# A change to a kernel

A Trainium2 kernel in Tile. Each change is traced through the code before it is run; then its result is given, and at the end why.

## The inputs

From the reference program:

~~~python
D_MODEL = 1024
BATCH = 1
SEQ = 128
DEPTH = 2
DEC_BATCH = 1
DEC_SEQ = 1024
PAST_LEN = 128
GRID_W = 64
F32 = jnp.float32
MLA_HEADS = 8
QK_NOPE = 64
QK_ROPE = 32
QK_HEAD = QK_NOPE + QK_ROPE
V_HEAD = 64
Q_RANK = 256
KV_RANK = 128
ROPE_THETA = 10000.0
Q_BLOCK = 128
SSD_HEADS = 4
SSD_HEAD_DIM = 64
SSD_INNER = SSD_HEADS * SSD_HEAD_DIM
SSD_GROUPS = 2
SSD_STATE = 64
SSD_CONV = 5
SSD_CHUNK = 128
CM_CH = 256
CM_WIDTH = 31
D_FF = -(-8 * D_MODEL // (3 * 256)) * 256
N_MOD = 6
MLA_IN = Q_RANK + KV_RANK + QK_ROPE
SSD_XBC = SSD_INNER + 2 * SSD_GROUPS * SSD_STATE
SSD_IN = SSD_INNER + SSD_XBC + 2 * SSD_HEADS
CM_IN = 2 * CM_CH
OFF_SSD = MLA_IN
OFF_CM = MLA_IN + SSD_IN
IN_WIDTH = OFF_CM + CM_IN
MIX_WIDTH = MLA_HEADS * V_HEAD + SSD_INNER + CM_CH
kernel_name = 'hybrid_mla_ssd_conformer_dit_step'
_first_inputs = setup_inputs
_narrow_inputs = setup_inputs
~~~

The reference program's inputs, by name, type and shape:

~~~text
x_prompt: float32 [1, 128, 1024]
x_sample: float32 [1, 1024, 1024]
c: float32 [1, 1024]
cache_ckv: float32 [1, 2, 128, 128]
cache_krope: float32 [1, 2, 128, 32]
state_ssd: float32 [1, 2, 2, 4, 64, 64]
c_ctx: float32 [1024]
w_ada: float32 [2, 1024, 6144]
b_ada: float32 [2, 6144]
g_mix: float32 [2, 1024]
w_in: float32 [2, 1024, 1704]
g_q: float32 [2, 256]
w_uq: float32 [2, 256, 768]
g_kv: float32 [2, 128]
w_ukv: float32 [2, 128, 1024]
ssd_conv_w: float32 [2, 5, 512]
ssd_conv_b: float32 [2, 512]
ssd_dt_bias: float32 [2, 2, 4]
ssd_a_log: float32 [2, 2, 4]
ssd_d: float32 [2, 2, 4]
ssd_norm_g: float32 [2, 256]
cm_conv_w: float32 [2, 31, 256]
cm_conv_b: float32 [2, 256]
cm_ln_g: float32 [2, 256]
cm_ln_b: float32 [2, 256]
w_out: float32 [2, 1024, 1024]
g_ffn: float32 [2, 1024]
w_gate: float32 [2, 1024, 2816]
w_up: float32 [2, 1024, 2816]
w_down: float32 [2, 2816, 1024]
g_final: float32 [1024]
~~~

## The kernel

This version passes the check below. Parts that the changes do not touch are left out, as marked.

~~~python
from itertools import chain as chain_
import numpy as np
import concourse.bass as bass
import concourse.tile as tile
from concourse import mybir
F32 = mybir.dt.float32
F32R = mybir.dt.float32r
I32 = mybir.dt.int32
AF = mybir.ActivationFunctionType
ALU = mybir.AluOpType
AX = mybir.AxisListType
L = 2
D = 1024
KD = 8
TP = 128
TS = 1024
T = TP + TS
CH = 384
NC3 = 3
FF = 2816
NF = FF // 128
NH = 8
NPAIR = 4
SCALE = 96 ** -0.5
RSQRT_MAGIC = float(0x5F3759DF)
XP = 2
XW = TP + TS + 3 * XP
CPD = 15
CW = TP + TS + 3 * CPD
CO = CW - 2 * CPD
PAR = {}
# ... lines 32 to 36 left out
NPAR = _o
ROW = {"dtb": 0, "alog": 8, "dd": 16, "gq": 24, "gkv": 280}
NROW = 408
CST = {n: 128 * i for i, n in enumerate(("ident", "LE", "GE", "GT", "LT"))}
NCST = 5 * 128 + 2
def segs(c):
    return [(0, TP, 0), (TP, CH, 1)] if c == 0 else [(0, CH, 1)]
def build(tc, nc, ap, dbg=None):
    V, S, G, PE, Q = nc.vector, nc.scalar, nc.gpsimd, nc.tensor, nc.sync
    PSUM = bass.MemoryType.PSUM
    def pool(name, side="left", space=None, bufs=1):
        kw = {"space": space} if space is not None else {"side": side, "reuse_waits": "tile"}
        return tc.alloc_tile_pool(name=name, bufs=bufs, **kw)
    def dump(name, t):
        if dbg and name in dbg:
            Q.dma_start(ap["dbg_" + name], t)
    ps = pool("ps", space=PSUM)
    dram = pool("dram", space=bass.MemoryType.DRAM)
    const = pool("const")
    sm = pool("sm")
    wp = pool("wp")
    hl_pool = pool("hl")
    def bank(tag):
        n = {"A": 5, "T": 2, "V": 1}[tag]
        return ps.tile([128, 512], F32, tag=tag, name="ps" + tag, bufs=n)
    def add_to(eng, out, a, b):
        eng.tensor_tensor(out, a, b, ALU.add)
    def lo_part(eng, out, x, hi):
        eng.tensor_tensor(out, x, hi.bitcast(F32), ALU.subtract)
    def copy(out, x):
        S.activation(out, x, AF.Copy)
    def load_w(src, eng=None, pool_=None, name=""):
        n = src.free_size() if not isinstance(src.free_size, int) else src.free_size
        st = wp.tile([128, 1024], F32, tag="ws", name="ws", bufs=3)
        Q.dma_start(st[:, :n], src)
        if pool_ is None:
            wh = wp.tile([128, 1024], F32R, tag="wh", name="wh", bufs=4)
            wl = wp.tile([128, 1024], F32R, tag="wl", name="wl", bufs=4)
        else:
            wh = pool_.tile([128, n], F32R, name="wh" + name)
            wl = pool_.tile([128, n], F32R, name="wl" + name)
# ... lines 78 to 80 left out
    def mm3(out, terms):
        n = len(terms)
        for i, (sh, sl, mh, ml) in enumerate(terms):
            PE.matmul(out, sh, mh, start=i == 0, stop=False)
            PE.matmul(out, sh, ml, start=False, stop=False)
            PE.matmul(out, sl, mh, start=False, stop=i == n - 1)
    def hl_tile(name, dt=F32R):
        return hl_pool.tile([128, KD * CH], dt, tag="hl", name=name, bufs=6)
    def hl_chunk(name):
        return hl_tile(name).rearrange("p (k t) -> p k t", k=KD)
    cst = const.tile([128, NCST], F32, name="cst")
    par = const.tile([128, NPAR], F32, name="par")
    rows = const.tile([128, NROW], F32, name="rows")
    rt = const.tile([128, 2, 9, 32], F32, name="rt")
    gtlt = const.tile([128, 256], F32R, name="gtlt")
    ones = const.tile([128, 128], F32, name="ones")
    cond = const.tile([128, KD, 32], F32, name="cond")
    modT = [const.tile([128, 48, 2], F32, name=f"mod{l}") for l in range(L)]
    amod = [const.tile([128, 2, KD, 2], F32, name=f"am{l}") for l in range(L)]
    cin = const.tile([128, KD, 2], F32, name="cin")
# ... lines 101 to 108 left out
    msk = cst[:, NCST - 2:NCST]
    M_in = (cst[:, CST["LE"]:CST["LE"] + 128], cst[:, CST["GE"]:CST["GE"] + 128])
    M_st = (cst[:, CST["GT"]:CST["GT"] + 128], cst[:, CST["LT"]:CST["LT"] + 128])
    M_sr = (gtlt[:, 0:128], gtlt[:, 128:256])
    def P(name, i):
        return par[:, PAR[name] + i:PAR[name] + i + 1]
    def small(w, tag, bufs=2):
        return sm.tile([128, w], F32, tag=tag, name=tag, bufs=bufs)
    def rsqrt(v, w):
        y = small(w, "ry")
        t = small(w, "rt")
        V.tensor_scalar(y.bitcast(I32), v.bitcast(I32), -0.5, RSQRT_MAGIC, ALU.mult, ALU.add)
        for _ in range(3):
            V.scalar_tensor_tensor(t, y, -0.5, y, ALU.mult, ALU.mult)
            V.tensor_mul(t, t, v)
            V.scalar_tensor_tensor(y, t, 1.5, y, ALU.add, ALU.mult)
        return y
    def spread(r, dg, tag):
        dg = dg.rearrange("p (a b) -> p a b", a=3)
        V.tensor_mul(dg, ident.unsqueeze(1).to_broadcast([128, 3, 128]),
                     r.unsqueeze(2).to_broadcast([128, 3, 128]))
        b = bank(tag)
        PE.matmul(b[:, :CH], ones, dg.rearrange("p a b -> p (a b)"), start=True, stop=True)
        return b
    KO = (0, 4, 1, 5, 2, 6, 3, 7)
    def adas(rounds, stage=None, ahead=2):
        stage = stage or wp
        steps = [(l, r, q, k) for l, r in rounds for q in range(4) for k in range(0, KD, 2)]
        loads = []
        m = None
        for n in range(len(steps) + ahead):
            if n < len(steps):
                l, r, q, k = steps[n]
                loads.append(stage.tile([128, 1024], F32, tag="ws", name="ws", bufs=ahead + 1))
                Q.dma_start(loads[-1], ap["w_ada"][l, r, q, k // 2])
            if n >= ahead:
                l, r, q, k = steps[n - ahead]
                st = loads.pop(0)
                if k == 0:
                    m = sm.tile([128, 128], F32, tag="ms", name="ms", bufs=2)
                b = bank("A")
                for kk in range(2):
                    for j in range(4):
                        o = 512 * kk + 128 * j
                        PE.matmul(b[32 * j:32 * j + 32, :128], cond[:, k + kk, :], st[:, o:o + 128],
                                  start=kk == 0, stop=kk == 1)
                if k:
                    add_to(V, m, b[:, :128], m)
                else:
                    copy(m, b[:, :128])
                if k == KD - 2:
                    ada_end(l, r, q, m)
            yield
    def ada_end(l, r, q, m):
        b = bank("T")
        PE.transpose(b[:, :128], m, ident)
        src = b[:, :128].rearrange("p (j c) -> p j c", j=4)[:, :, 0:2]
        bias = par[:, PAR["b_ada"] + 48 * l + 16 * r:PAR["b_ada"] + 48 * l + 16 * r + 16]
        bias = bias.rearrange("p (j q) -> p j q", j=4)[:, :, q].unsqueeze(2).to_broadcast([128, 4, 2])
        dst = modT[l][:, 16 * r:16 * r + 16, :].rearrange("p (j q) c -> p j q c", j=4)[:, :, q]
        V.tensor_add(dst, src, bias)
        for which, rr, base, nm in ((0, 0, 8, "g_mix"), (1, 2, 32, "g_ffn")):
            if r == rr:
                g = par[:, PAR[nm] + 8 * l:PAR[nm] + 8 * l + 8].rearrange("p (j q) -> p j q", j=2)
                g = g[:, :, q].unsqueeze(2).to_broadcast([128, 2, 2])
                V.scalar_tensor_tensor(amod[l][:, which].rearrange("p (j q) c -> p j q c", j=2)[:, :, q],
                                       modT[l][:, base:base + 8, :].rearrange("p (j q) c -> p j q c", j=2)[:, :, q],
                                       1.0, g, ALU.add, ALU.mult)
    def drain(g):
        for _ in g:
            pass
    def ntile(p, tag, bufs):
        return p.tile([128, CH], F32, tag=tag, name=tag, bufs=bufs)
    def norm_r(x, p, sqs=None):
        if sqs is None:
            acc = [ntile(p, "na", 2), ntile(p, "na", 2)]
            for k in range(KD):
                sq = acc[k] if k < 2 else ntile(p, "nq", 1)
                S.activation(sq, x[:, k, :], AF.Square)
                if k >= 2:
                    add_to(V, acc[k % 2], sq, acc[k % 2])
        else:
            sq = [sqs[:, k] for k in range(KD)]
            for k in range(KD):
                S.activation(sq[k], x[:, k, :], AF.Square)
                if 0 < k < KD - 2:
                    add_to(G, sq[0], sq[k], sq[0])
            acc = [sq[0], sq[-2], sq[-1]]
        b = bank("V")
# ... lines 198 to 203 left out
        V.reduce_sum(v, b[:, 0:3 * n].rearrange("p (t j) -> p t j", t=3), axis=AX.X)
        V.tensor_scalar(v, v, 1.0 / D, 1e-6, ALU.mult, ALU.add)
        tag, n = ("nr", 1) if sqs is None else ("nu", 2)
        rb = spread(rsqrt(v, 3), ntile(p, tag, n), "T")
# ... lines 208 to 212 left out
    def norm_mod(x, c, l, which, p, rs=None):
        rs = rs or norm_r(x, p)
        sh = 0 if which == 0 else 24
        hh, hl = hl_chunk("hh"), hl_chunk("hl")
        for n, k in enumerate(KO):
            u = ntile(p, "nu", 2)
            if n % 2:
                G.tensor_tensor(u, x[:, k, :], rs, ALU.mult)
            for a, b, s in segs(c):
                av = amod[l][:, which, k, s:s + 1]
                sv = modT[l][:, sh + k, s:s + 1]
                if n % 2:
                    S.activation(hh[:, k, a:b], u[:, a:b], AF.Identity, bias=sv, scale=av)
                    G.tensor_scalar(u[:, a:b], u[:, a:b], av, sv, ALU.mult, ALU.add)
                    V.tensor_sub(hl[:, k, a:b], u[:, a:b], hh[:, k, a:b].bitcast(F32))
                else:
                    V.scalar_tensor_tensor(u[:, a:b], x[:, k, a:b], av, rs[:, a:b], ALU.mult, ALU.mult)
                    S.activation(hh[:, k, a:b], u[:, a:b], AF.Identity, bias=sv)
                    V.scalar_tensor_tensor(hl[:, k, a:b], u[:, a:b], sv, hh[:, k, a:b].bitcast(F32),
                                           ALU.add, ALU.subtract)
        return hh, hl
    def x_pools():
        ps_ = [pool("nrm", side="right")]
        X = [None] * NC3
        for c in (2, 1, 0):
            ps_.append(pool(f"x{c}", side="right"))
            X[c] = ps_[-1].tile([128, KD, CH], F32, name=f"x{c}")
        return X, ps_
    def release(ps_):
        for p in reversed(ps_):
            p.release()
    X, xps = x_pools()
    np_ = xps[0]
    def load_gw(l):
        return [load_w(ap["w_fm"][l, 4 + m], (V, G)[m % 2]) for m in range(4)]
    sp = pool("sp")
    first = adas([(0, 0)], sp, 6)
    for _ in range(4):
        next(first)
# ... lines 252 to 259 left out
    xs_dram = [dram.tile([128, KD, CH], F32, name=f"xsave{c}") for c in range(NC3)]
    H = [norm_mod(X[c], c, 0, 0, np_, rs if c == 0 else None) for c in range(NC3)]
    sp.release()
    for l in range(L):
        Q.dma_start(rows, ap["rows"][l].partition_broadcast(128))
        z_dram = dram.tile([128, 9, 256], F32, name=f"z{l}")
        m_dram = [{k: dram.tile([128, n, CH], F32, name=f"mixed{l}_{c}_{k}")
                   for k, n in ((0, 2), (2, 1), (3, 1), (4, 2), (6, 2))} for c in range(NC3)]
        release(xps)
        def h_terms(c, w):
            hh, hl = H[c]
            return [(w[0][:, 128 * k:128 * k + 128], w[1][:, 128 * k:128 * k + 128], hh[:, k], hl[:, k])
                    for k in KO]
        r4 = pool("r4")
        def r4t(name):
            return r4.tile([128, CW], F32, tag="r4", name=name, bufs=5)
        w0p = pool("w0p")
        NZ = 264
# ... lines 278 to 280 left out
        wz = [load_w(ap[n][l], pool_=w0p, name=n) for n in ("w_za", "w_zb", "w_zc")]
        xc = [r4t(f"raw{m}") for m in range(4)]
        for m in range(4):
            for a in (0, XP + TP, XW - XP):
                V.memset(xc[m][:, a:a + XP], 0.0)
        dtr = sm.tile([128, 2, 9, 4], F32, tag="dtr", name="dtr", bufs=1)
        dtb = rows[:, 0:8].rearrange("p (d h) -> p d h", d=2)
        for c in range(NC3):
# ... lines 289 to 295 left out
            for t in range(3 * c, 3 * c + 3):
                b0 = bank("A")
                o = 128 * (t % 3)
                mm3(b0[:, :NZ], [(hh[:, k, o:o + 128], hl[:, k, o:o + 128],
                                  wz[k // 3][0][:, NZ * (k % 3):NZ * (k % 3) + NZ],
                                  wz[k // 3][1][:, NZ * (k % 3):NZ * (k % 3) + NZ]) for k in range(KD)])
                zs = w0p.tile([128, 256], F32, tag="zs", name="zs", bufs=2)
                S.activation(zs, b0[:, :256], AF.Silu)
# ... lines 304 to 306 left out
            for m in range(4):
                wx = 20 * l + 5 * m
                r2 = w0p.tile([128, CH + XP], F32, tag="xt", name="xt", bufs=2)
                V.tensor_scalar(r2[:, :b - a], xc[m][:, a:b], P("xw", wx), P("xb", 4 * l + m), ALU.mult, ALU.add)
                for t in range(1, 5):
                    V.scalar_tensor_tensor(r2[:, :b - a], xc[m][:, a + t:b + t], P("xw", wx + t), r2[:, :b - a],
                                           ALU.mult, ALU.add)
                S.activation(xc[m][:, a:b], r2[:, :b - a], AF.Silu)
        w0p.release()
        w1p = pool("w1p")
        def tmp(w, tag, bufs, dt=F32):
            return w1p.tile([128, w], dt, tag=tag, name=tag, bufs=bufs)
        tmp(512, "mv", 3, F32R)
        tmp(512, "E", 4)
        def xcol(t):
            return 128 * t + (XP if t else 0)
        def st_(name, w=72, dt=F32):
            return w1p.tile([128, w], dt, name=name)
        x0 = dtr.rearrange("p d c h -> p (d c h)")
        sp1, sp2, dt = tmp(256, "y", 2), tmp(256, "y", 2), st_("dt")
        ax, e1, q1, s2 = sp1[:, 0:72], sp1[:, 72:144], sp1[:, 144:216], sp2[:, 0:72]
        V.scalar_tensor_tensor(ax, x0, -1.0, x0, ALU.mult, ALU.max)
        S.activation(e1, ax, AF.Exp, scale=-1.0)
        V.tensor_scalar_add(ax, e1, 2.0)
        V.reciprocal(ax, ax)
# ... lines 332 to 334 left out
        for n in (15, 13, 11, 9, 7, 5, 3):
            V.scalar_tensor_tensor(q1, q1, 1.0 / n, s2, ALU.add, ALU.mult)
        V.scalar_tensor_tensor(q1, q1, 1.0, e1, ALU.add, ALU.mult)
        V.tensor_scalar_max(dt, x0, 0.0)
        V.scalar_tensor_tensor(dt, q1, 2.0, dt, ALU.mult, ALU.add)
        ea, da = st_("ea", 8), st_("da")
        dah, dal = st_("dah", 72, F32R), st_("dal", 72, F32R)
        S.activation(ea, rows[:, 8:16], AF.Exp)
        def v4(x):
            return x.rearrange("p (d c h) -> p d c h", d=2, c=9)
        V.tensor_scalar_mul(ea, ea, -1.0)
        V.tensor_mul(v4(da), v4(dt), ea.rearrange("p (d h) -> p d h", d=2).unsqueeze(2).to_broadcast([128, 2, 9, 4]))
        copy(dah, da)
        V.tensor_sub(dal, da, dah.bitcast(F32))
        b0, b1 = bank("T"), bank("T")
        for i, m in enumerate(M_in + M_st):
            d = i % 2
            PE.matmul(b0[:, 36 * i:36 * i + 36], m, da[:, 36 * d:36 * d + 36], start=True, stop=True)
        for g in range(2):
            PE.matmul(b1[64 * g:64 * g + 64, :36].rearrange("p (d c h) -> p d c h", d=2, c=9), ones[:, 0:64],
                      v4(da)[:, :, :, 2 * g:2 * g + 2], start=True, stop=True)
        ex, dtot, wd = st_("ex", 144), st_("dtot", 36), st_("wd")
        S.activation(ex, b0[:, :144], AF.Exp)
        S.activation(dtot, b1[:, :36], AF.Exp)
        V.tensor_mul(wd, dt, ex[:, 72:144])
        dtv = dtot.rearrange("p (d c h) -> p d c h", d=2, c=9)
        if l == 0:
            dump("dt", dt)
        xst = w1p.tile([128, 9, 256], F32, name="xst")
        Hin = w1p.tile([128, 8, 2, 128], F32, name="Hin")
# ... lines 365 to 369 left out
        def ssd_states():
            for c in range(9):
                b0 = bank("T")
                for m in range(3):
                    PE.transpose(b0[:, 128 * m:128 * m + 128], xc[m][:, xcol(c):xcol(c) + 128], ident)
                copy(xst[:, c], b0[:, :256])
                bt = tmp(128, "bt", 3)
                copy(bt, b0[:, 256:384])
                xw = tmp(512, "of", 2).rearrange("p (d h q) -> p d h q", d=2, h=4)
                G.tensor_tensor(xw, xst[:, c].rearrange("p (h q) -> p h q", h=4).unsqueeze(1).to_broadcast([128, 2, 4, 64]),
                                v4(wd)[:, :, c, :].unsqueeze(3).to_broadcast([128, 2, 4, 64]), ALU.mult)
                b0 = bank("T")
                for g in range(2):
                    PE.matmul(b0[64 * g:64 * g + 64, :256].rearrange("p (d h q) -> p d h q", d=2, h=2),
                              bt[:, 64 * g:64 + 64 * g], xw[:, :, 2 * g:2 * g + 2, :], start=True, stop=True)
                if c == 0:
                    fin = tmp(256, "y", 2)
                    copy(fin, b0[:, :256])
                    Q.dma_start(ap["new_ssd"][l], fin)
                    yield
                    continue
                if c < 8:
                    for h in range(2):
                        V.scalar_tensor_tensor(Hin[:, c, 0, 64 * h:64 * h + 64], Hin[:, c - 1, 0, 64 * h:64 * h + 64],
                                               dtv[:, 0, c, h:h + 1], b0[:, 64 * h:64 * h + 64], ALU.mult, ALU.add)
                if c > 1:
                    copy(Hin[:, c - 2, 1], b0[:, 128:256])
                if c < 8:
                    yield
            for c in range(8, 1, -1):
                for h in range(2):
                    hs = Hin[:, c - 2, 1, 64 * h:64 * h + 64]
                    V.scalar_tensor_tensor(hs, Hin[:, c - 1, 1, 64 * h:64 * h + 64], dtv[:, 1, c, h:h + 1], hs,
                                           ALU.mult, ALU.add)
        def ssd_out():
            yz, late = [], None
            def tail():
                k, ys = late
                for j in range(2):
                    tb = bank("V")
                    for t in range(3):
                        PE.transpose(tb[:, 128 * t:128 * t + 128], ys[t][:, 128 * j:128 * j + 128], ident)
                    mo = tmp(CH, "sg", 2)
                    S.activation(mo, tb[:, :CH], AF.Copy, scale=P("ng", 2 * l + j))
                    S.dma_start(m_dram[k][4][:, j], mo)
            for c in range(9):
                o = xcol(c)
                W = [tmp(512, "E", 4).rearrange("p (h t) -> p h t", h=4) for _ in range(2)]
                for d in range(2):
                    G.tensor_tensor(W[d], M_in[d].unsqueeze(1).to_broadcast([128, 4, 128]),
                                    v4(dt)[:, d, c, :].unsqueeze(2).to_broadcast([128, 4, 128]), ALU.mult)
                add_to(V, W[0], W[1], W[0])
                W = W[0]
                gb = [bank("A"), bank("A")]
                for g in range(2):
                    PE.matmul(gb[g][:, :128], xc[2][64 * g:64 * g + 64, o:o + 128],
                              xc[3][64 * g:64 * g + 64, o:o + 128], start=True, stop=True)
                for g in range(2):
                    V.tensor_mul(W[:, 2 * g:2 * g + 2], W[:, 2 * g:2 * g + 2],
                                 gb[g][:, :128].unsqueeze(1).to_broadcast([128, 2, 128]))
                db = bank("A")
                for d in range(2):
                    for i, (dd, en) in enumerate(((dah, V), (dal, G))):
                        mv = tmp(512, "mv", 3, F32R).rearrange("p (h t) -> p h t", h=4)
                        en.tensor_tensor(mv, M_in[d].unsqueeze(1).to_broadcast([128, 4, 128]),
                                        v4(dd.bitcast(F32))[:, d, c, :].unsqueeze(2).to_broadcast([128, 4, 128]), ALU.mult)
                        PE.matmul(db, M_sr[d], mv.rearrange("p h t -> p (h t)"), start=d + i == 0, stop=d + i == 2)
                E = tmp(512, "E", 4).rearrange("p (h t) -> p h t", h=4)
                S.activation(E, db.rearrange("p (h t) -> p h t", h=4), AF.Exp)
                V.tensor_mul(E, E, W)
                if c == 8:
                    lat["ct"] = r4t("ct")
                    G.tensor_copy(lat["ct"][:, 0:1], E[:, 0, 0:1])
                if late:
                    tail()
                    late = None
                yb = bank("T")
                for h in range(4):
                    PE.matmul(yb[:, 64 * h:64 * h + 64], E[:, h], xst[:, c, 64 * h:64 * h + 64], start=True, stop=True)
                y = tmp(256, "y", 2)
                e = G if c < 5 else V
                e.tensor_tensor(y.rearrange("p (h q) -> p h q", h=4), xst[:, c].rearrange("p (h q) -> p h q", h=4),
                                dsum.unsqueeze(2).to_broadcast([128, 4, 64]), ALU.mult)
                V.tensor_add(y, y, yb[:, :256])
                if c:
                    of = tmp(512, "of", 2).rearrange("p (d h q) -> p d h q", d=2, h=4)
                    for g in range(2):
                        ob = bank("T")
                        PE.matmul(ob[:, :256], xc[3][64 * g:64 * g + 64, o:o + 128],
                                  Hin[64 * g:64 * g + 64, c - 1].rearrange("p d n -> p (d n)"), start=True, stop=True)
                        V.tensor_mul(of[:, :, 2 * g:2 * g + 2], ob[:, :256].rearrange("p (d h q) -> p d h q", d=2, h=2),
                                     v4(ex[:, 0:72])[:, :, c, 2 * g:2 * g + 2].unsqueeze(3).to_broadcast([128, 2, 2, 64]))
                    for d in range(2):
                        add_to(e, y, of[:, d].rearrange("p h q -> p (h q)"), y)
                z = tmp(256, "zr", 4)
                Q.dma_start(z, z_dram[:, c])
                V.tensor_mul(z, z, y)
                S.activation(y, z, AF.Square, accum_out=ssz[:, c:c + 1])
                yz.append(z)
                if c % 3 == 2:
                    v = small(3, "nv")
                    V.tensor_scalar(v, ssz[:, c - 2:c + 1], 1.0 / 256, 1e-6, ALU.mult, ALU.add)
                    r = rsqrt(v, 3)
                    for t in range(3):
                        V.tensor_scalar_mul(yz[t], yz[t], r[:, t:t + 1])
                    late = (c // 3, yz)
                    yz = []
                yield
            tail()
        glu = [None, None]
        def conv_in():
            for j in range(2):
                g = glu[j] = r4t(f"glu{j}")
                for a in (0, CPD + TP, CW - CPD):
                    G.memset(g[:, a:a + CPD], 0.0)
                gw = [load_w(ap["w_fm"][l, 2 * j + i]) for i in range(2)]
                for c in range(NC3):
                    pa, pb = bank("A"), bank("A")
                    mm3(pa[:, :CH], h_terms(c, gw[0]))
                    mm3(pb[:, :CH], h_terms(c, gw[1]))
                    sg = tmp(CH, "sg", 2)
                    S.activation(sg, pb[:, :CH], AF.Sigmoid)
                    for a, b, s in segs(c):
# ... lines 493 to 495 left out
        NT1 = 416
        lat = {}
        KC = ((0, 512), (512, 896), (896, 1280))
        def split(hi, lo, x):
            copy(hi, x)
            V.tensor_sub(lo, x, hi.bitcast(F32))
        def latent(c):
            if c not in lat:
                t = hl_tile(f"lat{c}")
                lat[c] = (t[:, :4 * CH].rearrange("p (i j t) -> p i j t", i=2, j=2),
                          t[:, 4 * CH:4 * CH + 1024].rearrange("p (i t) -> p i t", i=2),
                          tmp(512, "krr", 1))
            return lat[c]
        def token_major():
            w1 = [load_w(ap["w_t1"][l, i], V) for i in range(4)]
            tail = iter(())
            for c in range(NC3):
                ss = small(6, "ss")
                hh, hl = H[c]
                tns = []
                for t in range(3):
                    b0 = bank("A")
                    mm3(b0[:, :NT1], [
                        (hh[:, k, 128 * t:128 * t + 128], hl[:, k, 128 * t:128 * t + 128],
                         w1[k // 2][0][:, NT1 * (k % 2):NT1 * (k % 2) + NT1],
                         w1[k // 2][1][:, NT1 * (k % 2):NT1 * (k % 2) + NT1]) for k in range(KD)])
                    tn = tmp(NT1, "tn", 3)
                    copy(tn, b0[:, :NT1])
                    jk = tmp(256, "y", 2)
                    S.activation(jk, tn[:, 0:256], AF.Square, accum_out=ss[:, t:t + 1])
                    S.activation(jk[:, 0:128], tn[:, 256:384], AF.Square, accum_out=ss[:, 3 + t:4 + t])
                    tns.append(tn)
                    if t == 0:
                        drain(tail)
                    lat["t"] = 3 * c + t + 1
                    yield
                tail = token_tail(c, tns, ss)
# ... lines 533 to 535 left out
        def token_tail(c, tns, ss):
# ... lines 537 to 539 left out
            for t in range(3):
                kr = tmp(64, "kr", 2).rearrange("p (j n) -> p j n", j=2)
                k4 = tmp(128, "bt", 3).rearrange("p (r n) -> p r n", r=4)
                raw = tns[t][:, 384:416]
                V.tensor_mul(kr[:, 0], raw, rt[:, 0, 3 * c + t, :])
                def half(x, i):
                    return x.rearrange("p (a h i) -> p a h i", a=2, h=2)[:, :, i, :]
                for hf in range(2):
                    V.tensor_mul(half(kr[:, 1], hf), half(raw, 1 - hf), half(rt[:, 1, 3 * c + t, :], hf))
                V.tensor_add(k4, kr[:, 0].unsqueeze(1).to_broadcast([128, 4, 32]),
                             kr[:, 1].unsqueeze(1).to_broadcast([128, 4, 32]))
                k4s.append(k4)
            v = small(6, "v6")
            V.tensor_scalar(v[:, 0:3], ss[:, 0:3], 1.0 / 256, 1e-6, ALU.mult, ALU.add)
            V.tensor_scalar(v[:, 3:6], ss[:, 3:6], 1.0 / 128, 1e-6, ALU.mult, ALU.add)
            r = rsqrt(v, 6)
            for t in range(3):
# ... lines 557 to 571 left out
            for j in (2, 0, 1):
# ... lines 573 to 577 left out
                else:
                    for a, b, s in segs(c):
                        o = 128 if c == 0 and s else 0
                        split(ck[:, 0, o + a:o + b], ck[:, 1, o + a:o + b], b0[:, a:b])
        def step(g, n=1):
            for _ in range(n):
                next(g, None)
        st, cv, tm, so = ssd_states(), conv_in(), token_major(), ssd_out()
        gens = {"c": cv, "S": st, "t": tm, "o": so}
        KT = []
        vt = {}
        def latents():
            _, ck, kr = latent(0)
            old = tmp(128, "bt", 3)
            Q.dma_start(old, ap["ckvT"][l])
            split(ck[:, 0, 128:256], ck[:, 1, 128:256], old)
            for i in range(4):
                Q.dma_start(kr[32 * i:32 * i + 32, 128:256], ap["krT"][l])
            lat["w"] = [load_w(ap[n][l], V if n == "w_ukv" else G) for n in ("w_ukv", "w_uqr", "w_uqn")]
            yield
            def rope(c):
                k0, k1 = KC[c]
                for kt, a, b in zip(KT, (64, 0), (128, 64)):
                    split(kt[a:b, 0, k0:k1], kt[a:b, 1, k0:k1], lat[c][2][a:b, :k1 - k0])
            KT.extend(hl_tile(f"K{i}")[:, :2560].rearrange("p (j t) -> p j t", j=2) for i in range(2))
            rope(0)
            yield
            rope(1)
            yield
            while lat["t"] < 9:
                next(tm)
            vt[0] = hl_tile("vv", F32)[:, :2560].rearrange("p (t n) -> p t n", t=10)
            prep_k(0, (0, 1))
            prep_v(0, (0, 1))
            drain(tm)
            rope(2)
        def prep_v(r, cs=range(NC3)):
            if r:
                vt[r] = hl_tile("vv", F32)[:, :2560].rearrange("p (t n) -> p t n", t=10)
            w = lat["w"][0]
            for c in cs:
                ck = lat[c][1]
                for t in range(KC[c][0] // 128, KC[c][1] // 128):
                    b0 = bank("A")
                    o = 128 * t - KC[c][0]
                    mm3(b0[:, :256], [(ck[:, 0, o:o + 128], ck[:, 1, o:o + 128],
                                       w[0][:, 512 + 256 * r:768 + 256 * r], w[1][:, 512 + 256 * r:768 + 256 * r])])
                    copy(vt[r][:, t], b0[:, :256])
        def prep_k(i, cs=range(NC3)):
            w = lat["w"][0]
            for c in cs:
                a, b = KC[c]
                b0 = bank("A")
                ck = lat[c][1]
                mm3(b0[:, :b - a], [(w[0][:, 128 * i:128 * i + 128], w[1][:, 128 * i:128 * i + 128],
                                     ck[:, 0, :b - a], ck[:, 1, :b - a])])
                for j in range(2):
                    p0, p1 = 64 * j, 64 * j + 64
                    copy(KT[j][p0:p1, 0, a:b], b0[p0:p1, :b - a])
                    V.tensor_sub(KT[j][p0:p1, 1, a:b], b0[p0:p1, :b - a], KT[j][p0:p1, 0, a:b].bitcast(F32))
        gens["l"] = latents()
        for x in "cSSSSScSSScSooccoctotottotototlolltl":
            step(gens[x])
        for x in "cStl":
            drain(gens[x])
        _, wr, wq = lat["w"]
        qr = {}
        def prep_r(r, cs=range(NC3)):
            if r not in qr:
                qr[r] = at.tile([128, T], F32, tag="qr", name="qr", bufs=1)
            for c in cs:
                tb = [at.tile([128, CH], F32, tag="tb", name="tb", bufs=4) for _ in range(2)]
                for n in range(2):
                    Q.dma_start(tb[n], ap["rf"][:, c, n])
                    b0 = bank("A")
                    o = 512 * n + 128 * r
                    mm3(b0[:, :CH], [(wr[0][:, o + 256 * k:o + 256 * k + 128], wr[1][:, o + 256 * k:o + 256 * k + 128],
                                      lat[c][0][:, 0, k], lat[c][0][:, 1, k]) for k in range(2)])
                    V.tensor_mul(tb[n], tb[n], b0[:, :CH])
                add_to(V, qr[r][:, CH * c:CH * c + CH], tb[0], tb[1])
        drain(so)
        w1p.release()
        at = pool("at")
        prep_r(0, (0, 1))
        prep_k(0, (2,))
        prep_v(0, (2,))
        prep_r(0, (2,))
        def prep_q(i, c):
            b0 = bank("A")
            mm3(b0[:, :CH], [(wq[0][:, 512 * k + 128 * i:512 * k + 128 * i + 128], wq[1][:, 512 * k + 128 * i:512 * k + 128 * i + 128],
                              lat[c][0][:, 0, k], lat[c][0][:, 1, k]) for k in range(2)])
            out = []
            for j in range(2):
                q = at.tile([128, 2, CH], F32R, tag=f"q{j}", name=f"q{j}", bufs=2)
# ... lines 672 to 676 left out
                mk = msk[p0:p1, i % 2:i % 2 + 1]
                S.activation(q[p0:p1, 0], src, AF.Copy, scale=mk)
                V.scalar_tensor_tensor(q[p0:p1, 1], src, mk, q[p0:p1, 0].bitcast(F32), ALU.mult, ALU.subtract)
                out.append(q)
            return out
        class Tile_:
            def __init__(self, i, t, q, mo):
                self.i, self.t, self.q, self.mo = i, t, q, mo
                self.sl = small(8, "sl", 3)
                self.prs = []
            def scores(self, j):
# ... lines 688 to 691 left out
                pr = at.tile([128, T], F32, tag="P", name="P", bufs=4)
                mx = small(4, "mx", 3)
                bs = []
                for b, (k0, w) in enumerate(blocks):
                    b0 = bank("A")
                    bs.append(b0)
# ... lines 698 to 701 left out
                V.tensor_scalar_mul(mx[:, 3:4], mx[:, 3:4] if n > 1 else mx[:, 0:1], -SCALE)
                for b, (k0, w) in enumerate(blocks):
                    S.activation(pr[:, CH * b:CH * b + w], bs[b][:, :w], AF.Exp, bias=mx[:, 3:4], scale=SCALE,
                                 accum_out=sl[:, 3 * j + b:3 * j + b + 1])
                self.prs.append(pr)
# ... lines 707 to 713 left out
            def attend(self):
# ... lines 715 to 718 left out
                for a in range(0, len(kts), 2):
# ... lines 720 to 725 left out
                    pt = at.tile([128, 512], F32, tag="pt", name="pt", bufs=3)
# ... lines 727 to 729 left out
                    else:
                        copy(pt[:, :w], tb[:, :w])
                    for u, kt in enumerate(grp):
                        for j in range(2):
                            h = 2 * (i % 2) + j
                            PE.matmul(ob[64 * j:64 * j + 64, :128], vv[:, kt, 64 * h:64 * h + 64],
                                      pt[:, 256 * u + 128 * j:256 * u + 128 * j + 128],
                                      start=kt == kts[0], stop=kt == kts[-1])
                    if a == 4:
                        yield
                dl = at.tile([128, 2, 128], F32, tag="dl", name="dl", bufs=2)
                V.tensor_tensor(dl, ident.unsqueeze(1).to_broadcast([128, 2, 128]),
                                sl[:, 6:8].unsqueeze(2).to_broadcast([128, 2, 128]), ALU.mult)
                rb = bank("T")
                for j in range(2):
                    PE.matmul(rb[64 * j:64 * j + 64, :128], ones[:, 0:64], dl[:, j], start=True, stop=True)
                rs = at.tile([128, 128], F32, tag="rs", name="rs", bufs=2)
                copy(rs, rb[:, :128])
                V.tensor_mul(mo[:, 128 * (t % 3):128 * (t % 3) + 128], ob[:, :128], rs)
                if t % 3 == 2:
                    (S if i == 3 else Q).dma_start(m_dram[t // 3][i if i > 1 else 0][:, i % 2 if i < 2 else 0], mo)
        acc = [None, None]
        def conv_taps():
            ct = lat["ct"]
            for j in range(2):
                w0 = 62 * l + 31 * j
                acc[j] = r4t(f"acc{j}")
                G.tensor_scalar(acc[j][:, :CO], glu[j][:, 0:CO], P("cw", w0), P("cb", 2 * l + j), ALU.mult, ALU.add)
                yield
                for t in range(1, 31):
                    G.tensor_scalar(ct[:, :CO], glu[j][:, t:t + CO], P("cw", w0 + t), 1.0, ALU.mult, ALU.mult)
                    add_to(G, acc[j][:, :CO], ct[:, :CO], acc[j][:, :CO])
                    yield
        def conv_norm(c):
            sg_ = [(a, b, 384 * c + CPD * s) for a, b, s in segs(c)]
            b0 = bank("A")
            for a, b, o in sg_:
                for j in range(2):
                    PE.matmul(b0[:, a:b], ones, acc[j][:, o + a:o + b], start=j == 0, stop=j == 1)
            cen = [at.tile([128, CH], F32, tag="tb", name="cen", bufs=4) for _ in range(2)]
            for a, b, o in sg_:
                for j in range(2):
                    V.scalar_tensor_tensor(cen[j][:, a:b], b0[:, a:b], -1.0 / 256, acc[j][:, o + a:o + b],
                                           ALU.mult, ALU.add)
            yield
            sq = at.tile([128, CH], F32, tag="tb", name="lsq", bufs=4)
            S.activation(sq, cen[0], AF.Square)
            s2 = at.tile([128, CH], F32, tag="tb", name="lsr", bufs=4)
            S.activation(s2, cen[1], AF.Square)
            add_to(V, sq, s2, sq)
            yield
            b0 = bank("T")
            for t in range(3):
                PE.matmul(b0[:, t:t + 1], sq[:, 128 * t:128 * t + 128], ones[:, 0:1], start=True, stop=True)
            v = small(3, "nv")
            V.tensor_scalar(v, b0[:, 0:3], 1.0 / 256, 1e-5, ALU.mult, ALU.add)
            dg = at.tile([128, CH], F32, tag="tb", name="dg", bufs=4)
            r = rsqrt(v, 3)
            yield
            rb = spread(r, dg, "A")
            for j in range(2):
                V.scalar_tensor_tensor(cen[j], cen[j], P("lg", 2 * l + j), rb[:, :CH], ALU.mult, ALU.mult)
                S.activation(cen[j], cen[j], AF.Silu, bias=P("lb", 2 * l + j))
                Q.dma_start(m_dram[c][6][:, j], cen[j])
        taps = conv_taps()
        ag = adas([(0, 1), (0, 2), (1, 0), (1, 1), (1, 2)]) if l == 0 else iter(())
        norms = chain_(*(conv_norm(c) for c in range(NC3)))
        prev = iter(())
        qs = {}
        for i in range(NPAIR):
            if i:
                prep_k(i)
            if i == 2:
                prep_r(1)
            qs[i, 0] = prep_q(i, 0)
            for c in range(NC3):
                mo = at.tile([128, CH], F32, tag="mo", name="mo", bufs=2)
                for t in range(3 * c, 3 * c + 3):
                    cur = Tile_(i, t, qs[i, c], mo)
                    cur.scores(0)
                    if i == 2 and t == 1:
                        prep_v(1)
                    next(ag, None)
                    next(prev, None)
                    cur.scores(1)
                    next(ag, None)
                    drain(prev)
                    prev = cur.attend()
                    if t == 3 * c and c + 1 < NC3:
                        qs[i, c + 1] = prep_q(i, c + 1)
                    if t % 2:
                        next(ag, None)
                    for _ in range(3):
                        next(taps, None)
# ... lines 824 to 832 left out
        MX = []
        for c in range(NC3):
            mf = mp.tile([128, KD, CH], F32, tag="mf", name="mf", bufs=2)
# ... lines 836 to 843 left out
        def wo_group(m, w, c):
            mh, ml = MX[c]
            b0 = bank("A")
            mm3(b0[:, :CH], [(w[0][:, 128 * k:128 * k + 128], w[1][:, 128 * k:128 * k + 128], mh[:, k], ml[:, k])
                             for k in (4, 5, 6, 7, 0, 1, 2, 3)])
            for a, b, s in segs(c):
                V.scalar_tensor_tensor(X[c][:, m, a:b], b0[:, a:b], modT[l][:, 16 + m, s:s + 1], X[c][:, m, a:b],
                                       ALU.mult, ALU.add)
        wo = [load_w(ap["w_out"][l, m]) for m in range(4)]
        for c in range(NC3):
# ... lines 854 to 856 left out
        H = []
# ... lines 858 to 864 left out
        def gate_up(f):
            wg = load_w(ap["w_gate"][l, f])
            wu = load_w(ap["w_up"][l, f])
            fh = fp.tile([128, T], F32R, tag="fh", name="fh", bufs=3)
            fl = fp.tile([128, T], F32R, tag="fl", name="fl", bufs=3)
            fts[f] = (fh, fl)
            for c in range(NC3):
# ... lines 872 to 874 left out
                sg = fp.tile([128, CH], F32, tag="fs", name="fs", bufs=2)
# ... lines 876 to 881 left out
        def finish(c):
# ... lines 883 to 886 left out
            if c < NC3 - 1:
# ... lines 888 to 892 left out
                return
            rb = norm_r(X[c], np_, hl_tile("sq", F32).rearrange("p (k t) -> p k t", k=KD))
            apply(1, nextH[0])
            for k in range(KD):
                S.activation(X[c][:, k], X[c][:, k], AF.Copy, scale=P("g_final", k))
            for k in range(KD):
                V.tensor_mul(X[c][:, k], X[c][:, k], rb)
            for a, b in ((0, 1), (1, 2), (2, 4), (4, 6), (6, 8)):
                S.dma_start(ap["yT"][:, c, a:b], X[c][:, a:b])
        def apply(c, rs):
            for k in range(KD):
                if c or k in (1, 4):
                    G.tensor_tensor(X[c][:, k], X[c][:, k], rs, ALU.mult)
                    S.activation(X[c][:, k], X[c][:, k], AF.Copy, scale=P("g_final", k))
                else:
                    V.scalar_tensor_tensor(X[c][:, k], X[c][:, k], P("g_final", k), rs, ALU.mult, ALU.mult)
                if k % 2:
                    Q.dma_start(ap["yT"][:, c, k - 1:k + 1], X[c][:, k - 1:k + 1])
        nextH = []
        count = [0]
        def down(bl, last=None):
            ws = [load_w(ap["w_down"][l, 2 * bl + i]) for i in range(2)]
            def group(m, c):
                count[0] += 1
                b0 = bank("A" if last or count[0] % 2 else "T")
                mm3(b0[:, :CH], [(ws[i][0][:, 128 * m:128 * m + 128], ws[i][1][:, 128 * m:128 * m + 128],
                                  fts[2 * bl + i][0][:, CH * c:CH * c + CH], fts[2 * bl + i][1][:, CH * c:CH * c + CH])
                                 for i in range(2)])
                for a, b, s in segs(c):
                    V.scalar_tensor_tensor(X[c][:, m, a:b], b0[:, a:b], modT[l][:, 40 + m, s:s + 1], X[c][:, m, a:b],
                                           ALU.mult, ALU.add)
            if last:
                for c in range(NC3):
                    next(last)
                    for m in range(KD):
                        group(m, c)
                    finish(c)
# ... lines 930 to 942 left out
        H = nextH
# ... lines 944 to 963 left out
def layouts(i):
    f = {k: np.asarray(v) for k, v in i.items()}
    A = np.ascontiguousarray
# ... lines 967 to 996 left out
    def pp(a):
        return a.reshape(-1, 128).T
# ... lines 999 to 1014 left out
    fmt = np.stack([np.tile(cos.T, (4, 1)), np.tile(sin.T, (4, 1))], axis=1)
    o["rf"] = A(fmt.reshape(128, 2, NC3, CH).transpose(0, 2, 1, 3))
    return o
OUTS = {"yT": (128, NC3, KD, CH), "new_ckv": (L, 128, 128), "new_krope": (L, 128, 32), "new_ssd": (L, 128, 256)}
def results(r):
    y = np.asarray(r["yT"]).transpose(1, 3, 2, 0).reshape(T, D)
    ssd = np.asarray(r["new_ssd"]).reshape(L, 2, 64, 2, 2, 64).transpose(0, 3, 1, 4, 5, 2).reshape(1, L, 2, 4, 64, 64)
    A = np.ascontiguousarray
    return (A(y[None, :TP]), A(y[None, TP:]), np.asarray(r["new_ckv"])[None], np.asarray(r["new_krope"])[None], A(ssd))
def kernel(**inputs):
    import concourse.bacc as bacc
    from concourse.bass_utils import run_bass_kernel_spmd
    arrays = layouts(inputs)
    nc = bacc.Bacc("TRN2", target_bir_lowering=False, num_devices=1)
    ap = {n: nc.dram_tensor(n, a.shape, mybir.dt.from_np(a.dtype), kind="ExternalInput").ap() for n, a in arrays.items()}
    for n, s in OUTS.items():
        ap[n] = nc.dram_tensor(n, s, F32, kind="ExternalOutput").ap()
    with tile.TileContext(nc, schedule_with_timeline_sim=True) as tc:
        build(tc, nc, ap)
    r = run_bass_kernel_spmd(nc, [arrays], core_ids=[0])
    return results(r.results[0])
~~~

## The check

Each version is built for the chip and then run in the instruction-level simulator with its race detector on. The run must end, and the outputs must be finite and agree with the reference within bounds. A version can fail by a data race, a semaphore race, a deadlock, NaN or inf, wrong values, a read of memory that it has not written, or a refusal by the build. The simulator fills memory that was never written with NaN and refuses most reads of bytes that still belong to an earlier tile. Tile gives a tile its slot at its first write; tiles of one tag take their slots in the order in which the code first writes them, while other ready work may be reordered; a deadlock over slots is found when the kernel is built. The race detector takes semaphore waits and drains, with what follows from them, as order. Queue order serves between TensorE's matmuls and transposes, except in the row-tile case below; on another engine it does not order a compute instruction's write after an earlier compute instruction's read, whatever the distance. It also counts as data races, when nothing orders them, two engines on one PSUM bank and 32-partition quadrant, reads included; two matmuls from different row tiles of one tiling mode into one bank and quadrant; and two Pool instructions in which different Q7 cores both read or both write the same 16 partitions, the cores being counted from each operand's start partition. A wait on an engine's compute instruction covers its earlier compute instructions. Most reads of SBUF or PSUM bytes last written under another tensor's name are refused, padding included.

## Change 1, to the kernel above

~~~diff
--- before.py
+++ after.py
@@ -145,18 +145,15 @@
                 l, r, q, k = steps[n - ahead]
                 st = loads.pop(0)
                 if k == 0:
-                    m = sm.tile([128, 128], F32, tag="ms", name="ms", bufs=2)
-                b = bank("A")
+                    b = bank("A")
                 for kk in range(2):
                     for j in range(4):
                         o = 512 * kk + 128 * j
                         PE.matmul(b[32 * j:32 * j + 32, :128], cond[:, k + kk, :], st[:, o:o + 128],
-                                  start=kk == 0, stop=kk == 1)
-                if k:
-                    add_to(V, m, b[:, :128], m)
-                else:
+                                  start=k + kk == 0, stop=k + kk == KD - 1)
+                if k == KD - 2:
+                    m = sm.tile([128, 128], F32, tag="ms", name="ms", bufs=2)
                     copy(m, b[:, :128])
-                if k == KD - 2:
                     ada_end(l, r, q, m)
             yield
     def ada_end(l, r, q, m):
@@ -636,8 +633,10 @@
                     copy(KT[j][p0:p1, 0, a:b], b0[p0:p1, :b - a])
                     V.tensor_sub(KT[j][p0:p1, 1, a:b], b0[p0:p1, :b - a], KT[j][p0:p1, 0, a:b].bitcast(F32))
         gens["l"] = latents()
+        ag = adas([(0, 1), (0, 2), (1, 0), (1, 1), (1, 2)]) if l == 0 else iter(())
         for x in "cSSSSScSSScSooccoctotottotototlolltl":
             step(gens[x])
+            step(ag, 2)
         for x in "cStl":
             drain(gens[x])
         _, wr, wq = lat["w"]
@@ -792,7 +791,6 @@
                 S.activation(cen[j], cen[j], AF.Silu, bias=P("lb", 2 * l + j))
                 Q.dma_start(m_dram[c][6][:, j], cen[j])
         taps = conv_taps()
-        ag = adas([(0, 1), (0, 2), (1, 0), (1, 1), (1, 2)]) if l == 0 else iter(())
         norms = chain_(*(conv_norm(c) for c in range(NC3)))
         prev = iter(())
         qs = {}
~~~

### Trace

1. Hunks in order.
   - `adas`: one PSUM tile `b` (tag "A", 5 slots) is taken at `k == 0` and kept over four steps. `start` holds only at k+kk = 0, `stop` at 7. `m` (tag "ms") is written once by `copy`, at k = 6.
   - Interleave: `ag` is created before the step string, and `step(ag, 2)` follows every character. This adds "ws" tiles of `wp` (3 slots), "A" banks, "ms" and "T" to that phase.
   - The old creation of `ag` is removed; its later `next(ag, None)` calls remain.

2. Does accumulation over four steps lose a partial sum? For each j the output is `b[32 * j:32 * j + 32, :128]`, a separate quadrant. The Trainium skill's PSUM page says that `first_mm` clears one bank × the written quadrants. The first matmul in each quadrant has k+kk = 0, the other seven have no start, and no other live tile is in this bank. K is 128, so no differing row tiles arise. The sum is sound.

3. Are `b` and `m` defined where used? With n = 2, k = 0 sets `b`; k = 2, 4, 6 reuse the generator local. `copy(m, b[:, :128])` writes all of `m` before the transpose in `ada_end`. PE write, then ACT read of that tile is a dependency that Tile tracks. Closed.

4. Is holding one "A" bank too much? `ssd_out` has `gb` (2) and `db` (1) live, `conv_in` has `pa`, `pb`, `token_major` has one. Three plus one is below five. The slot count closes this for free slots, not for the order of first writes.

5. Who shares "ws"? `load_w` takes `wp.tile(..., tag="ws", bufs=3)`; `adas` with `stage = wp` and `ahead=2` takes the same tag with `bufs=ahead + 1` = 3. Between two `adas` steps, two loaded tiles await consumption, leaving one slot. The `load_w` calls in this phase are two in each j of `conv_in`, four in `token_major` (w1), three in `latents`.

6. Can the three loads in `latents` stick? The unpooled `wh` and `wl` tags have 4 slots each. `w1 = [load_w(ap["w_t1"][l, i], V) for i in range(4)]` fills all four, and every token's `mm3` reads all of them through `w1[k // 2]`, to token index 8. So the first `latents` load cannot get a `wh` slot, and its "ws" tile cannot be released, until token index 8's matmuls end. The conversion lines 78 to 80 are left out, but `wh`/`wl` have only `st` as source in `load_w`.

7. Where are the tokens then? The string has 36 characters; the first "l" is index 30. Seven "t" precede it (18, 20, 22, 23, 25, 27, 29), so at most seven tokens are written. The eighth "t" is index 34, and the ninth token comes inside the last "l" through `while lat["t"] < 9`.

8. Where is `adas`? Layer 0 has 5·4·4 = 80 steps. Before index 30, 60 iterations have run: loads 0..59 issued, steps 0..57 consumed. Loads 58 and 59 hold two "ws" slots.
   - Index 30: the w_ukv load takes the third slot. Then iterations 60 and 61 write load 60, step 58, load 61, step 59.
   - The matmuls of steps 58 and 59 (k = 4, 6) need only tiles already loaded and the held `b`, so they can go ahead; their two slots pass to w_uqr and w_uqn, which come before load 60 in tag order.
   - Now all three "ws" slots hold `latents` weights that wait for `wh`. Load 60 has none.

9. Does anything wait on load 60 that the tokens need? After index 31, iteration 62 processes step 60: 60 % 4 = 0, so k = 0 and `b = bank("A")` gets its first write from a matmul that reads load 60. Tokens 7 and 8 take `b0 = bank("A")` later in the code, at indices 34 and 35. Tiles of one tag are first written in code order, so those banks wait for step 60's.

10. The ring: load 60 waits for a "ws" slot; that waits for the w_ukv conversion; that waits for a `wh` slot of w1; that waits for token 8's `mm3`; that waits for its "A" first write behind step 60; that waits for load 60. Reordering other ready work cannot break this, since each link is a slot or the first-write order. Free "A" banks do not help.

11. Earlier loads: w1 at index 18 needs the `gw` slots, whose last users are the sixth "c" at index 17, before it. No ring is shown there. The later `next(ag, None)` calls would find ten iterations left, then exhaustion, which is harmless.

12. The accumulation is sound; the move into the string closes a slot ring in layer 0 on every schedule. The build is expected to find a deadlock.

Verdict before the run: it deadlocks (chance of passing: 4 in 100).

### Result

The version deadlocked.

~~~text
DeadlockException: Deadlock detected!
Tile ws_3406 (needed by I-3407, InstDMACopy from kernel.py::143) is waiting for a slot of tag 'ws' (without tag= or offset=, a tile's tag is its name) of pool 'wp' (bufs=3); all of that tag's slots are held by ws_3388, ws_3394, ws_3400.
Tile wh_3390 (needed by I-3392, InstActivation from kernel.py::67) is waiting for a slot of tag 'wh' (without tag= or offset=, a tile's tag is its name) of pool 'wp' (bufs=4); all of that tag's slots are held by wh_2447, wh_2453, wh_2459, wh_2465.
If the tiles on a line above must be live at the same time, raise bufs= for their tag or give some of them another tag.
  line 1030, in kernel: with tile.TileContext(nc, schedule_with_timeline_sim=True) as tc:
~~~

## Trying a fix

Step 10 found this ring. `ws_3406` is load 60; `ws_3388`, `ws_3394` and `ws_3400` are the three `latents` weights; `wh_3390` is w_ukv's, behind w1's `wh_2447` to `wh_2465`. The repair must keep further `adas` banks out of the remaining tokens' way.

~~~diff
--- before.py
+++ after.py
@@ -637,5 +637,6 @@
         for x in "cSSSSScSSScSooccoctotottotototlolltl":
             step(gens[x])
-            step(ag, 2)
+            if "w" not in lat:
+                step(ag, 2)
         for x in "cStl":
             drain(gens[x])
~~~

`lat["w"]` appears at index 30, so `ag` stops after 60 iterations; the 22 left run in the pair loop. Load 60 and step 60's bank then follow every token in code. Loads 58 and 59 and one "A" bank stay held until steps 58 and 59, which need no new slot for their matmuls. No space is added. The risk is "A" pressure with `scores` or `attend`, whose lines are partly left out; three score banks plus one likely fit. Chance of passing: 85 in 100.

The patched version passed the check.

The pass confirms that the ring is gone and that the four-step accumulation gives right values; the patched version was not run on a chip. The patch cures the fault. It gives up the `ag` steps beside the string's last six characters, leaving them to the pair loop. A staging tag of its own for `adas`, if room for it were made in SBUF, would give load 60 a slot without moving any bank, so the "must" before the patch is too strong; this was not run. The forecast's score-bank count leaned on the left-out `blocks` lines.

## Why change 1 failed

The deciding rules are the check's, that tiles of one tag are first written in code order, and the code's slot counts. A tile whose first write cannot run yet, for want of a slot or of the data it reads, therefore holds back every later tile of its tag, free slots or not. Before the change, `ag` was created after `taps = conv_taps()`, so no `adas` load or bank stood between the `latents` loads and the last tokens.

On a chip. The build stops while the instructions are being ordered, so no program exists and nothing reaches a chip.

The trace in hindsight. Steps 6 to 10 decided it, and their counts hold. Step 10 says that each link is a slot or the first-write order, which is too narrow: some links are plain reads, such as step 60's matmul reading load 60, and reordering cannot break those either. The message settles the slot holders in "ws" and in "wh". The "A" link of step 9 is not printed there; the patched version, which moves step 60's bank behind the last tokens together with load 60, passes, which fits that link but does not test it apart from the load. Steps 6 and 11 lean on left-out lines: the conversion inside `load_w`, and the yields of `conv_in` that place the last `gw` use at index 17. The accumulation judged sound in step 2 has now run to right values in the simulator. No second fault showed.

To carry over. When a generator that loads through a shared slot tag is stepped among other generators, list the tag's holders at each step in code order. Check whether their release needs an instruction whose tile, in that tag or another, comes in its tag's order after one that waits for the new load.
